# A change to a kernel

A Trainium2 kernel in raw Bass. Each change is traced through the code before it is run; then its result is given, and at the end why.

## The inputs

From the reference program:

~~~python
D_MODEL = 1024
BATCH = 1
SEQ = 256
DEPTH = 4
DEC_BATCH = 8
DEC_SEQ = 8
PAST_LEN = 2048
PAGE_SIZE = 128
N_MIXERS = 4
EPS = 1e-6
CHUNK = 128
D_A = D_MODEL
A_GROUPS = 8
A_GDIM = D_A // A_GROUPS
POOL_WINDOWS = (2, 4, 8, 16)
POOL_GROUPS = len(POOL_WINDOWS)
POOL_GDIM = D_MODEL // POOL_GROUPS
POOL_BUF = max(POOL_WINDOWS) - 1
D_C = D_MODEL
CONV_WIDTH = 31
CONV_BUF = CONV_WIDTH - 1
GDN_HEADS = 8
GDN_DK = 128
GDN_DV = 128
GDN_CONV = 4
GDN_BUF = GDN_CONV - 1
GDN_QKV = GDN_HEADS * (2 * GDN_DK + GDN_DV)
GDN_CHUNK = 64
D_FF = 2816
FFN_CONV = 3
FFN_BUF = FFN_CONV - 1
N_A = (DEPTH + 3) // 4
N_B = (DEPTH + 2) // 4
N_C = (DEPTH + 1) // 4
N_D = DEPTH // 4
kernel_name = 'hybrid_chunkmlp_pool_conformer_gdn_step'
F32 = jnp.float32
~~~

The reference program's inputs, by name, type and shape:

~~~text
x_prompt: float32 [1, 256, 1024]
x_sample: float32 [8, 8, 1024]
state_pool: float32 [1, 8, 15, 1024]
state_conv: float32 [1, 8, 30, 1024]
state_gdn_conv: float32 [1, 8, 3, 3072]
state_gdn_S: float32 [1, 8, 8, 128, 128]
state_ffn_conv: float32 [4, 8, 2, 2816]
norm_mix_g: float32 [4, 1024]
norm_ffn_g: float32 [4, 1024]
norm_final_g: float32 [1024]
a_w_in: float32 [1, 1024, 2048]
a_b_in: float32 [1, 2048]
a_ln_g: float32 [1, 1024]
a_ln_b: float32 [1, 1024]
a_w_s: float32 [1, 8, 128, 128]
a_b_s: float32 [1, 8, 128]
a_w_out: float32 [1, 1024, 1024]
b_w_grp: float32 [1, 4, 256, 256]
b_scale: float32 [1, 1024]
c_w_pw1: float32 [1, 1024, 2048]
c_b_pw1: float32 [1, 2048]
c_w_dw: float32 [1, 31, 1024]
c_b_dw: float32 [1, 1024]
c_ln_g: float32 [1, 1024]
c_ln_b: float32 [1, 1024]
c_w_pw2: float32 [1, 1024, 1024]
c_b_pw2: float32 [1, 1024]
d_w_qkv: float32 [1, 1024, 3072]
d_w_conv: float32 [1, 4, 3072]
d_w_ab: float32 [1, 1024, 16]
d_dt_bias: float32 [1, 8]
d_a_log: float32 [1, 8]
d_w_g: float32 [1, 1024, 1024]
d_o_norm_g: float32 [1, 128]
d_w_out: float32 [1, 1024, 1024]
f_w_up: float32 [4, 1024, 5632]
f_w_dw: float32 [4, 3, 2816]
f_b_dw: float32 [4, 2816]
f_w_down: float32 [4, 2816, 1024]
~~~

## The kernel

This version passes the check below. Parts that the changes do not touch are left out, as marked.

~~~python
from contextlib import ExitStack
import concourse.bass as bass
from concourse import mybir
F32 = mybir.dt.float32
F32R = mybir.dt.float32r
ACT = mybir.ActivationFunctionType
ALU = mybir.AluOpType
P = 128
D = 1024
KT = D // P
SEQ, NB, DEC = 256, 8, 8
NT = SEQ + NB * DEC
# ... lines 13 to 19 left out
CONVW = 31
PETAPS = 14
POOLW = (2, 4, 8, 16)
CHUNK = 64
CHUNKS = SEQ // CHUNK
TW = 3 * P
HEADS = 8
# ... lines 27 to 29 left out
FW, PW, CW, QW = padded(2), padded(15), padded(30), padded(3)
def _columns():
    at, out = 0, {}
# ... lines 33 to 38 left out
COL, NCOL = _columns()
# ... lines 40 to 62 left out
def padded_at(h):
    return h + SEQ
class Steps:
    def __init__(self, eng, sem):
        self.eng, self.sem, self.n, self.off = eng, sem, 0, 0
    def mark(self, ins):
        ins.then_inc(self.sem, 1)
        self.n += 1
    def wait(self, but=0):
        self.eng.wait_ge(self.sem, self.off + (self.n - but))
    def enter(self, b, first, per):
        self.at, self.per = self.n, per
        self.off = b * per
        self.n -= first * per
# ... lines 77 to 81 left out
def trunk_kernel(nc, t, out, layers=DEPTH):
    ctx = ExitStack()
    with ctx:
        def sb(name, shape, dt=F32):
            return ctx.enter_context(nc.sbuf_tensor(name, shape, dt))
        def sem(name):
            return ctx.enter_context(nc.semaphore(name))
        bank = [ctx.enter_context(nc.psum_tensor(f"bank{i}", [P, 512], F32)) for i in range(8)]
        acc = bank[:4]
        stat = bank[4]
        mixb = bank[5:8]
# ... lines 93 to 104 left out
        R = sb("R", [P, NT])
# ... lines 106 to 111 left out
        fpad = [sb(f"fpad{i}", [P, QW]) for i in range(2)]
        ftap = [sb(f"ftap{i}", [P, QW]) for i in range(2)]
        fsil = [sb(f"fsil{i}", [P, QW]) for i in range(2)]
        fst = sb("fst", [P, 24 * 24])
        fnew = sb("fnew", [P, 24 * 27])
# ... lines 117 to 120 left out
        raw_full = [sem(f"raw_full{i}") for i in range(SLOTS)]
        hi_ready, lo_ready, unit_done = sem("hi_ready"), sem("lo_ready"), sem("unit_done")
        evac = sem("psum_evacuated")
        g_hi, g_ready = sem("g_hi"), sem("g_ready")
        sq_ready, ssq_ready = sem("sq_ready"), sem("ssq_ready")
        stat_done, std_ready = sem("stat_done"), sem("std_ready")
        h_mid, h_hi, h_ready = sem("h_mid"), sem("h_hi"), sem("h_ready")
        tap_ready, sil_ready = sem("tap_ready"), sem("sil_ready")
        hist_ready, tail_ready = sem("history_ready"), sem("tail_ready")
        par_in, x_in, fst_in, mix_in = sem("par_in"), sem("x_in"), sem("fst_in"), sem("mix_in")
        consts = sem("consts")
        dve_steps = sem("dve_steps")
        ln_sum, ln_stat, ln_std = sem("ln_sum"), sem("ln_stat"), sem("ln_std")
        gelu_done = sem("gelu_done")
        v_ready, vT_done, vtok_ready, mixed = sem("v_ready"), sem("vT_done"), sem("vtok_ready"), sem("mixed")
        mix_read = sem("mix_read")
        sig_ready, z_ready, ca_done = sem("sig_ready"), sem("z_ready"), sem("ca_done")
        conv_in, pool_in = sem("conv_in"), sem("pool_in")
        diag_ready, conv_done, conv_read = sem("diag_ready"), sem("conv_done"), sem("conv_read")
        gdn_in, rows_stored, rows_in = sem("gdn_in"), sem("rows_stored"), [sem("rows_in0"), sem("rows_in1")]
# ... lines 141 to 146 stand in the diff
        scores_ready, lt_ready, qt_ready = sem("scores_ready"), sem("lt_ready"), sem("qt_ready")
        kv_scaled, tt_ready, t_turned, t_ready = sem("kv_scaled"), sem("tt_ready"), sem("t_turned"), sem("t_ready")
        lt_done, b_ready, tb_done, inv_ready = sem("lt_done"), sem("b_ready"), sem("tb_done"), sem("inv_ready")
        w_done, u_done, w_ready = sem("w_done"), sem("u_done"), sem("w_ready")
        sv_done, vs_ready, vs_turned, vns_ready = sem("sv_done"), sem("vs_ready"), sem("vs_turned"), sem("vns_ready")
        vx_ready, sdec_ready, sx_done, ss_ready = sem("vx_ready"), sem("sdec_ready"), sem("sx_done"), sem("ss_ready")
        vn_ready, ws_done, su_done, s_ready = sem("vn_ready"), sem("ws_done"), sem("su_done"), sem("s_ready")
        o_done, osq_ready, osum_done, osd_ready = sem("o_done"), sem("osq_ready"), sem("osum_done"), sem("osd_ready")
        y_ready, y_stored, fout, stored = sem("y_ready"), sem("y_stored"), sem("fout"), sem("stored")
        def col(name, i=0):
            at = COL[name] + i if isinstance(i, int) else i + COL[name]
            return par[:, at:at + 1] if isinstance(at, int) else par[:, bass.ds(at, 1)]
        def tile_of(buf, m, width=NT):
            return buf[:, m * width:(m + 1) * width] if isinstance(m, int) else buf[:, bass.ds(m * width, width)]
        def prompt(ap):
            return ap[:, 0:SEQ]
        def sample(ap, b=NB):
            return ap[:, SEQ:NT].rearrange("p (b t) -> p b t", b=b)
        def in_pad(ap, h, first, n):
# ... lines 166 to 172 stand in the diff
        wbd = M[0:64, at + 1024:at + 1536]
        bsb = M[:, at + 1536:at + 2560]
        vtok = [M[:, at + 2560 + 384 * i:at + 2560 + 384 * (i + 1)] for i in range(2)]
        hp = [M[:, PW * i:PW * (i + 1)] for i in range(2)]
        lv = [M[:, PW * (2 + i):PW * (3 + i)] for i in range(2)]
        pst = M[:, 4 * PW:4 * PW + KT * NB * 15]
        pnew = M[:, 4 * PW + KT * NB * 15:4 * PW + KT * (2 * NB + 1) * 15]
        Z3 = M[:, 0:KT * NT]
        zpad = M[:, KT * NT:KT * NT + KT * CW]
        DVETAPS = CONVW - PETAPS
# ... lines 183 to 192 left out
        qk = place(2 * HEADS * NT)
# ... lines 194 to 200 left out
        kh, kb, qh, vf, kdec = two(TW), two(TW), two(TW), two(TW), two(TW)
        LT, TT, kw = two(TW), two(TW), two(TW)
        WQ = two(2 * NT)
        VN = two(CHUNKS * P)
        VNs = [ssq[:, 0:P], ssq[:, P:2 * P]]
        vsT = two(2 * NB * DEC)
        gate = [hb[:, :] for hb in hbuf]
        cols = place(3 * 5 * HEADS)
        dc = place(8)
        rqb, rkb, gcb = ([bx[x][:, NT * i:NT * (i + 1)] for x in range(2)] for i in range(3))
        beb = [a[:, :] for a in tmp]
        Tm = [bx[x][:, 0:TW] for x in range(2)]
        VX = bx
# ... lines 214 to 219 stand in the diff
        zeroed = [a[:, NT:TW] for a in (kh + vf)] + VN + VNs + [G1, RW, sq[0][:, NT:TW], sq[1][:, NT:TW]] \
            + [f[:, 0:3] for f in fpad]
        scr_g = nc.dram_tensor("scr_g", [HEADS, 2, NT], F32).ap()
        scr_n = nc.dram_tensor("scr_n", [2 * HEADS, NT], F32).ap()
        GDN_STORED = 18 + 1 + 2 * HEADS
        ZEROS = 11 + len(zeroed)
        BETA, GC, KDEC, EG = 0, 32, 64, 96
        C_BETA, C_GC, C_KDEC, C_EG, C_BEG = (HEADS * i for i in range(5))
        def tile3(ap):
            return ap.rearrange("p (n t) -> p n t", n=3)
        def bcast(ap, n, w):
            return ap.rearrange("p (n t) -> p n t", n=1).to_broadcast([P, n, w])
        def sampled(ap, n=DEC):
            return ap.rearrange("p (b t) -> p b t", b=NB)
        G_READY, RW_READY, RN_READY, ROWS_READY = 3, 4, 5, 6
        GT_READY, RW_READY_A = 5, 7
# ... lines 236 to 241 left out
        def _(sp):
            sp.dma_start(par[:, :], t["par"]).then_inc(par_in, 16)
            sp.dma_start(X[:, :], t["x"]).then_inc(x_in, 16)
            def load(name, l, b, k):
                u = b * 4 + (START[name, l] + k)
                if not isinstance(u, int) or u >= SLOTS:
                    sp.wait_ge(lo_ready, u - (SLOTS - 1))
                arr = t[name][l] if name[0] == "f" else t[name]
                if name == "f_down":
                    a, z = PARTS[k][0] * P, PARTS[k][1] * P
                    src = arr[b, :, a:z] if isinstance(b, int) else \
                        arr[bass.ds(b, 1), :, a:z].rearrange("a p n -> (a p) n")
                else:
                    z, a = arr.shape[-1], 0
                    src = arr[b * 4 + k, :, :] if isinstance(b, int) else \
# ... lines 257 to 263 left out
            def gdn_state_stores(b):
                for x in range(2):
# ... lines 266 to 268 left out
                    for name, buf in (("gdn_Sp", Sst[x]), ("gdn_Ss", SS[x])):
                        dst = out[name][h] if isinstance(h, int) else \
                            out[name][bass.ds(h, 1), :, :].rearrange("a p n -> (a p) n")
                        sp.dma_start(dst, buf).then_inc(stored, 16)
            def gdn_pair_loads(b):
                for k in range(SLOTS):
                    load("d_vg", 3, b, k)
                if isinstance(b, int):
# ... lines 277 to 279 left out
                for x in range(2):
                    h = b * 2 + x
                    if isinstance(b, int):
# ... lines 283 to 298 left out
            for name, l, n, w in phases:
                first = 0
                if name == "a_in":
                    for k in range(SLOTS):
                        load(name, l, 0, k)
                    first = 1
# ... lines 305 to 307 left out
                if name == "d_ab":
                    sp.wait_ge(unit_done, START["d_ab", 3])
                    sp.wait_ge(fout, 48)
                    sp.dma_start(dmask, t["d_mask"]).then_inc(gdn_in, 16)
                    sp.dma_start(fst[:, :], t["d_st"]).then_inc(gdn_in, 16)
                if name == "d_vg":
                    gdn_pair_loads(0)
                    with sp.Fori(1, 4) as b:
                        gdn_pair_loads(b)
                    continue
                if name == "d_out":
# ... lines 319 to 325 stand in the diff
                    if l > 0:
                        sp.wait_ge(fout, 16 * l)
                    sp.dma_start(fst[:, 0:FT * 16], t["f_st"][l]).then_inc(fst_in, 16)
                with sp.Fori(first, n // 4) as b:
                    for k in range(SLOTS):
                        load(name, l, b, k)
                if name == "f_up":
                    if l == 0:
                        sp.wait_ge(unit_done, START["f_up", 0] + 1)
                        sp.dma_start(out["chunk_v"], V3.rearrange("p (m t) -> p m t", t=NT)[:, :, 128:NT])\
# ... lines 336 to 339 left out
                    if l == 1:
                        sp.wait_ge(unit_done, START["f_up", 1] + 1)
                        sp.dma_start(out["pool"], pnew).then_inc(stored, 16)
                        if layers > 2:
                            sp.wait_ge(stored, 32)
                            for m in range(KT):
                                sp.dma_start(in_pad(tile_of(zpad, m, CW), 30, 0, 30), t["c_st"][m])\
                                    .then_inc(conv_in, 16)
                    if l == 2:
                        sp.wait_ge(unit_done, START["f_up", 2] + 1)
                        for m in range(KT):
                            z = tile_of(zpad, m, CW)
                            sp.dma_start(out["conv_p"][m], z[:, SEQ:SEQ + 30]).then_inc(stored, 16)
                            sp.dma_start(out["conv_s"][m], in_pad(z, 30, DEC, 30)).then_inc(stored, 16)
                        if layers > 3:
                            sp.wait_ge(stored, 32 + 16 * 16)
                if name == "f_down":
                    sp.wait_ge(tail_ready, (l + 1) * FT)
                    sp.dma_start(out["ffn"][l], fnew[:, 0:FT * 18]).then_inc(fout, 16)
            for m in range(KT):
                sp.wait_ge(y_ready, m + 1)
                sp.dma_start(out["y"][:, m * NT:(m + 1) * NT], tile_of(X, m)).then_inc(y_stored, 16)
            sp.wait_ge(y_stored, 16 * KT)
            sp.wait_ge(fout, 16 * layers)
            sp.wait_ge(stored, 16 * (1, 2, 18, GDN_STORED)[layers - 1])
        @block.gpsimd
        def _(pool):
# ... lines 367 to 372 left out
            for i in range(2):
                pool.memset(fpad[i][:, :], 0.0).then_inc(consts, 1)
            def split_lo(u, k, w):
                pool.wait_ge(hi_ready, u + 1)
                if not isinstance(u, int) or u >= SLOTS:
                    pool.wait_ge(unit_done, u - (SLOTS - 1))
                pool.tensor_tensor(wlo[k][:, 0:w], raw[k][:, 0:w], whi[k][:, 0:w].bitcast(F32),
                                   ALU.subtract).then_inc(lo_ready, 1)
            def conv_body(b):
                for i in range(2):
# ... lines 383 to 387 left out
                    at = m * CONVW + (COL["c_dw"] + DVETAPS)
# ... lines 389 to 392 left out
            def gdn_pair(b):
# ... lines 394 to 408 left out
                for x in range(2):
                    h = b * 2 + x
                    pool.wait_ge(sv_done, h + 1)
                    last = sampled(eg[x][:, SEQ:NT])[:, :, DEC - 1:DEC].to_broadcast([P, NB, P])
                    pool.tensor_tensor(sampled(SS[x]), sampled(SS[x]), last, ALU.mult).then_inc(sdec_ready, 1)
# ... lines 414 to 419 left out
            for name, l, n, w in phases:
                u0, first = START[name, l], 0
                if name == "a_in":
                    for k in range(4):
                        split_lo(k, k, w)
                    first = 1
# ... lines 426 to 431 left out
                if name == "d_out":
                    first = 1
# ... lines 434 to 462 left out
        def _(pe):
            def unit(u, k, hh, hl, dst, tiles, start=True, stop=True, ready=None):
                pe.wait_ge(hi_ready, u + 1)
                pe.wait_ge(lo_ready, u + 1)
                for n, kt in enumerate(tiles):
# ... lines 468 to 473 left out
                    ins = nc.tensor.matmul(dst, wl, h, start=False, stop=stop and n == len(tiles) - 1)
# ... lines 475 to 531 left out
            def v_transposes(g):
# ... lines 533 to 535 left out
                v, dst = tile_of(V3, g), mixb[g % 2]
# ... lines 537 to 539 left out
            def position_mix(g):
# ... lines 541 to 543 left out
                vt, w, dst = vtok[g % 2], wsT[:, g * 128:(g + 1) * 128], mixb[2]
# ... lines 545 to 559 left out
            if layers > 2:
                u0 = START["c_pw1", 2]
                def conv_taps_of(m, i):
# ... lines 563 to 566 left out
                    z, at = tile_of(zpad, m, CW), padded_at(30)
                    zs = z[:, at:at + NB * 38].rearrange("p (b t) -> p b t", b=NB)
                    for part in range(2):
                        for n in range(PETAPS):
                            k = DVETAPS + n
                            src = zs[:, :, k:k + DEC] if part else z[:, k:k + SEQ]
                            dst = sample(mixb[i]) if part else prompt(mixb[i])
                            ins = nc.tensor.matmul(dst, diag[i][:, n * P:(n + 1) * P], src,
                                                   start=n == 0, stop=n == PETAPS - 1)
                    ins.then_inc(conv_done, 1)
# ... lines 577 to 592 left out
            if layers > 3:
                u0 = START["d_ab", 3]
                pe.wait_ge(evac, u0)
# ... lines 596 to 599 left out
                def l2_sum(n, i):
                    pe.wait_ge(l2sq_ready, n + 1)
                    for c in range(3):
                        at = n + 16 * c
                        dst = mixb[0][:, at:at + 1] if isinstance(at, int) else mixb[0][:, bass.ds(at, 1)]
                        ins = nc.tensor.matmul(dst, sq[i][:, c * P:(c + 1) * P], ones[:, 0:1], start=True, stop=True)
                    ins.then_inc(l2sums, 1)
                def turn(dst, src, n=3, w=P):
                    for c in range(n):
                        ins = nc.tensor.transpose(dst[0:w, c * P:(c + 1) * P], src[:, c * w:(c + 1) * w], ident[:, :])
                    return ins
                u0 = START["d_qk", 3]
                for k in range(4):
                    in_unit(u0 + k, k)
                    if k == 0:
                        pe.wait_ge(ab_v, G_READY)
                        turn(mixb[1], G1).then_inc(ab_t, 1)
                    if k == 3:
                        l2_sum(0, 0)
                pe.wait_ge(ab_a, GT_READY)
                for c in range(3):
                    ins = nc.tensor.matmul(mixb[2][:, c * P:(c + 1) * P], gT[:, c * P:(c + 1) * P],
                                           mincl[:, c * P:(c + 1) * P], start=True, stop=True)
                ins.then_inc(ab_t, 1)
                with pe.Fori(1, 4) as b:
# ... lines 625 to 631 left out
                pe.wait_ge(ab_a, RW_READY_A)
                turn(mixb[1], RW).then_inc(ab_t, 1)
                pe.wait_ge(ab_v, RN_READY)
                turn(mixb[2], rnc, w=16).then_inc(ab_t, 1)
                def gdn_pair(b):
                    u0 = START["d_vg", 3]
                    if not isinstance(b, int):
# ... lines 639 to 645 left out
                    for x in range(2):
                        h, (ba, bb, bc, bd) = b * 2 + x, bank[4 * x:4 * x + 4]
                        if x == 0:
                            pe.wait_ge(evac, b * 4 + (u0 + 4))
                            if isinstance(b, int):
                                pe.wait_ge(ab_v, ROWS_READY)
                                pe.wait_ge(std_ready, 7)
                        pe.wait_ge(kb_ready, h + 1)
                        for c in T3:
                            nc.tensor.matmul(T(ba, c, (P, P, 64)[c]), T(kh[x], c), T(kb[x], c, (P, P, 64)[c]),
                                             start=True, stop=True)
                        for c in T3:
                            ins = nc.tensor.matmul(T(bb, c, (P, P, 64)[c]), T(kh[x], c), T(qh[x], c, (P, P, 64)[c]),
# ... lines 659 to 665 stand in the diff
                        turn(bank[4 * x], TT[x]).then_inc(t_turned, 1)
                    for lev in range(5):
                        n = 3 if lev < 2 else 2
                        for x in range(2):
                            ba = bank[4 * x]
                            if lev == 0:
                                pe.wait_ge(t_ready, b * 2 + (x + 1))
                            else:
                                pe.wait_ge(inv_ready, b * 10 + (2 * (lev - 1) + x + 1))
                            for c in range(n):
                                ins = nc.tensor.matmul(T(ba, c), T(LT[x], c), T(Tm[x], c), start=True, stop=True)
                            ins.then_inc(lt_done, 1)
                        for x in range(2):
# ... lines 679 to 682 left out
                            for c in range(n):
                                ins = nc.tensor.matmul(T(bc, c), T(Bm[x], c), T(TT[x], c), start=True, stop=True)
                            if lev < 4:
                                for c in range(n):
                                    ins = nc.tensor.matmul(T(bb, c), T(TT[x], c), T(Bm[x], c), start=True, stop=True)
                            ins.then_inc(tb_done, 1)
                    for x in range(2):
                        ba, bb, bc, bd = bank[4 * x:4 * x + 4]
                        pe.wait_ge(inv_ready, b * 10 + (9 + x))
                        for c in T3:
                            w = (P, P, 64)[c]
                            ins = nc.tensor.matmul(T(ba, c, w), T(kw[x], c), T(TT[x], c, w), start=True, stop=True)
                        ins.then_inc(w_done, 1)
                        nc.tensor.matmul(T(bb, 0), T(TT[x], 0), T(vp[x], 0), start=True, stop=True).then_inc(u_done, 1)
                    for x in range(2):
# ... lines 698 to 705 left out
                        for s_ in range(NB):
                            rhs = WQ[x].rearrange("p (n t) -> p n t", n=2)[:, :, SEQ + s_ * DEC:SEQ + (s_ + 1) * DEC]
                            dst = bd[:, SEQ:TW].rearrange("p (n t) -> p n t", n=2)[:, :, s_ * DEC:(s_ + 1) * DEC]
                            nc.tensor.matmul(dst, SS[x][:, s_ * P:(s_ + 1) * P], rhs, start=s_ == 0, stop=False)
                        nc.tensor.matmul(bd[:, NT:TW], T(vp[x], 2), TT[x][:, SEQ:NT], start=False, stop=True)\
                            .then_inc(sv_done, 1)
                    for c in range(1, CHUNKS):
# ... lines 713 to 725 left out
                        for x in range(2):
# ... lines 727 to 730 left out
                            ins = nc.tensor.matmul(bd[:, lo:lo + CHUNK], T(VN[x], c), QT[x][:, lo:lo + CHUNK],
# ... lines 732 to 736 left out
                            if c == CHUNKS - 1:
                                ins.then_inc(o_done, 1)
# ... lines 739 to 757 left out
        def _(act):
            def split_hi(u, full, k, w):
                act.wait_ge(raw_full[k], full)
                if not isinstance(u, int) or u >= SLOTS:
                    act.wait_ge(unit_done, u - (SLOTS - 1))
                nc.scalar.activation(whi[k][:, 0:w], raw[k][:, 0:w], ACT.Copy).then_inc(hi_ready, 1)
# ... lines 764 to 772 left out
            def separate(index):
                if not isinstance(index, int):
                    act.wait_ge(par_in, 16)
# ... lines 776 to 799 left out
            def up_body(l, b, first=False, last=False):
                u0, h0 = START["f_up", l], htile(l, True)
                for i in range(2):
# ... lines 803 to 811 left out
                    nc.scalar.activation(mixb[i][:, 0:FW - 2], mixb[i][:, 0:FW - 2], ACT.Silu,
                                         bias=col("f", j * 4 + (l * FT * 4 + 3))).then_inc(sil_ready, 1)
                    new = tile_of(fnew, j, 18).rearrange("p (b t) -> p b t", b=NB + 1)
                    nc.scalar.activation(new, tails(fpad[i], 2), ACT.Copy).then_inc(tail_ready, 1)
# ... lines 816 to 848 left out
            for n in range(16):
# ... lines 850 to 852 left out
                act.wait_ge(evac, n + 1)
                nc.scalar.activation(tile_of(V3 if n < 8 else U3, n % 8), tmp[n % 2][:, :],
                                     ACT.Gelu_apprx_tanh, bias=col("a_b", (8 + n) % 16)).then_inc(gelu_done, 1)
            std(ln_stat, 2, ln_std)
            for g in range(KT):
# ... lines 858 to 860 left out
                nc.scalar.activation(vtok[g % 2][:, 0:256], mixb[g % 2][:, 0:256], ACT.Copy)
                nc.scalar.activation(vtok[g % 2][0:64, 256:384], mixb[g % 2][0:64, 256:384], ACT.Copy)\
# ... lines 863 to 874 left out
            if layers > 2:
                u0 = START["c_pw1", 2]
                def glu_body(b, first=False):
                    for i in range(2):
                        m = b * 2 + i
                        ahead(u0, b, 2 * i, UNIT)
                        if first and i == 0:
                            std(stat_done, 5, std_ready)
                        ahead(u0, b, 2 * i + 1, UNIT)
                        act.wait_ge(evac, b * 4 + (u0 + 2 * i + 2))
                        separate(m)
                        nc.scalar.activation(tmb[i][:, :], tmb[i][:, :], ACT.Sigmoid,
                                             bias=col("c_b1", m * 2 + 1)).then_inc(sig_ready, 1)
                glu_body(0, True)
                with act.Fori(1, 3) as b:
# ... lines 890 to 892 left out
                for m in range(KT):
                    h0 = htile(2, False)
                    act.wait_ge(ca_done, m + 1)
                    act.wait_ge(h_ready, h0 + m - 1)
                    nc.scalar.activation(hbuf[m % 2][:, :], tmp[m % 2][:, :], ACT.Silu,
                                         scale=col("c_lg", m), bias=col("c_lb", m)).then_inc(h_mid, 1)
                    hidden_hi(h0 + m, m, m % 2)
                out_phase("c_pw2", 2)
                ffn(2)
            if layers > 3:
                for q in range(4):
                    ahead(START["d_ab", 3], 0, q, 0)
# ... lines 905 to 923 stand in the diff
                act.wait_ge(consts, ZEROS)
                act.wait_ge(ab_v, 1)
                nc.scalar.activation(RW[0:32, 0:NT], AB[0:32, 0:NT], ACT.Sigmoid).then_inc(ab_a, 1)
                act.wait_ge(ab_v, 2)
                nc.scalar.activation(KD[:, 0:NT], KD[:, 0:NT], ACT.Exp, scale=-1.0).then_inc(ab_a, 1)
                act.wait_ge(ab_a, 2)
# ... lines 930 to 938 stand in the diff
                    split_hi(u0 + k, 16 * (u0 // 4 + 1), k, UNIT)
                act.wait_ge(ab_v, RW_READY)
                nc.scalar.activation(RW[EG:EG + 32, 0:NT], G1[EG:EG + 32, 0:NT], ACT.Exp).then_inc(ab_a, 1)
                nc.scalar.activation(RW[KDEC:KDEC + 32, 0:NT], KD[KDEC:KDEC + 32, 0:NT], ACT.Exp).then_inc(ab_a, 1)
                act.wait_ge(l2sums, 16)
                ns = mixb[0][:, 0:48].rearrange("p (c two) -> p c two", two=2)
                rs = rnc.rearrange("p (c two) -> p c two", two=2)
                nc.scalar.activation(rs[:, :, 0], ns[:, :, 0], ACT.Sqrt, scale=float(P), bias=dc[:, 1:2]).then_inc(ab_a, 1)
                nc.scalar.activation(rs[:, :, 1], ns[:, :, 1], ACT.Sqrt, bias=eps[:, 0:1]).then_inc(ab_a, 1)
                act.wait_ge(ab_t, 3)
                nc.scalar.activation(cols.rearrange("p (n f h) -> p n f h", n=3, f=5)[:, :, 0:4, :],
                                     mixb[1][:, 0:TW].rearrange("p (n f h) -> p n f h", n=3, f=4)[:, :, :, 0:HEADS],
                                     ACT.Copy).then_inc(ab_a, 1)
                def gdn_pair(b):
                    u0 = START["d_vg", 3]
                    for x in range(2):
                        h = b * 2 + x
                        act.wait_ge(conv_taps, h + 17)
                        nc.scalar.activation(fsil[x][:, 0:QW - 3], ftap[x][:, 0:QW - 3], ACT.Tanh).then_inc(tanh_ready, 1)
                        act.wait_ge(evac, b * 4 + (u0 + 2 * x + 2))
                        nc.scalar.activation(gtanh[x], gate[x], ACT.Tanh).then_inc(tanh_ready, 1)
# ... lines 960 to 964 left out
                    for x in range(2):
                        act.wait_ge(t_turned, b * 2 + (x + 1))
                        nc.scalar.activation(Tm[x], bank[4 * x][:, 0:TW], ACT.Copy).then_inc(t_ready, 1)
                    for k in range(4):
                        split_hi(b * 4 + (u0 + 4 + k), b * 16 + 16 * (u0 // 4 + 2), k, UNIT)
                    for x in range(2):
                        act.wait_ge(w_done, b * 2 + (x + 1))
                        nc.scalar.activation(WQ[x][:, NT:2 * NT], bank[4 * x][:, 0:NT], ACT.Copy, scale=-1.0)\
# ... lines 973 to 983 left out
                with act.Fori(1, 4) as b:
# ... lines 985 to 990 left out
        def _(dve):
            S = Steps(dve, dve_steps)
            vec = nc.vector
            def hidden_lo(t_, kt, i):
                dve.wait_ge(h_hi, t_ + 1)
                vec.tensor_tensor(tile_of(Hl, kt), hbuf[i][:, :], tile_of(Hh, kt).bitcast(F32),
                                  ALU.subtract).then_inc(h_ready, 1)
            def residual(e, m, i, first):
# ... lines 999 to 1006 left out
                else:
                    dve.wait_ge(ssq_ready, m + e * KT)
                    vec.tensor_tensor(ssq[:, :], ssq[:, :], sq[i][:, 0:NT], ALU.add).then_inc(ssq_ready, 1)
            def factor(ready, value):
                dve.wait_ge(ready, value)
                S.mark(vec.reciprocal(R[:, :], sd[:, :]))
                S.wait()
# ... lines 1014 to 1017 left out
            def up_front(l, j, u, i):
                at, n = padded_at(2), FW - 2
                fp, ft = fpad[i], mixb[i]
                dve.wait_ge(unit_done, u + 1)
                dve.wait_ge(hist_ready, j + (l * FT + 1))
                S.mark(vec.tensor_tensor(fp[:, 2:at], prompt(acc[2 * i]), prompt(R), ALU.mult))
                vec.tensor_tensor(in_pad(fp, 2, 2, DEC), sample(acc[2 * i]), sample(R), ALU.mult).then_inc(evac, 1)
                dve.wait_ge(evac, u + 1)
                S.wait()
                w = j * 4 + l * FT * 4
                S.mark(vec.tensor_scalar(ft[:, 0:n], fp[:, 0:n], col("f", w), None, ALU.mult))
                S.wait()
                S.mark(vec.scalar_tensor_tensor(out=ft[:, 0:n], in0=fp[:, 1:n + 1], scalar=col("f", w + 1),
                                                in1=ft[:, 0:n], op0=ALU.mult, op1=ALU.add))
                S.wait()
                vec.scalar_tensor_tensor(out=ft[:, 0:n], in0=fp[:, 2:n + 2], scalar=col("f", w + 2),
                                         in1=ft[:, 0:n], op0=ALU.mult, op1=ALU.add).then_inc(tap_ready, 1)
            def up_mid(l, j, i):
                dve.wait_ge(sil_ready, j + (l * FT + 1))
                dve.wait_ge(evac, j * 2 + (START["f_up", l] + 2))
                at, h_ = padded_at(2), mixb[i]
# ... lines 1039 to 1149 left out
            if layers > 1:
# ... lines 1151 to 1153 left out
                h0, at = htile(1, False), padded_at(15)
                for m in range(KT):
# ... lines 1156 to 1163 left out
                    S.wait()
                    new = tile_of(pnew, m, 135)
# ... lines 1166 to 1168 left out
                    while size <= w:
                        dst = lv[n % 2]
                        S.mark(vec.tensor_tensor(dst[:, size - 1:PW], src[:, size - 1:PW],
                                                 src[:, size - 1 - size // 2:PW - size // 2], ALU.add))
                        S.wait()
# ... lines 1174 to 1181 left out
                    S.wait()
# ... lines 1183 to 1189 left out
            if layers > 2:
                factor(std_ready, 5)
                u0, at = START["c_pw1", 2], padded_at(30)
                dve.wait_ge(conv_in, 16 * KT)
                dve.wait_ge(consts, 11)
                def glu_body(b, first=False):
                    for i in range(2):
                        m = b * 2 + i
                        u = b * 4 + (u0 + 2 * i)
                        dve.wait_ge(unit_done, u + 1)
                        if not first:
                            dve.wait_ge(z_ready, m - 1)
                        vec.tensor_tensor(tmp[i][:, :], acc[2 * i][:, 0:NT], R[:, :], ALU.mult).then_inc(evac, 1)
                        dve.wait_ge(unit_done, u + 2)
                        vec.tensor_tensor(tmb[i][:, :], acc[2 * i + 1][:, 0:NT], R[:, :], ALU.mult).then_inc(evac, 1)
                        dve.wait_ge(sig_ready, m + 1)
                        z = tile_of(zpad, m, CW)
                        zs = z[:, at:at + NB * 38].rearrange("p (b t) -> p b t", b=NB)
                        S.mark(vec.scalar_tensor_tensor(out=z[:, 30:at], in0=prompt(tmp[i]), scalar=col("c_b1", m * 2),
                                                        in1=prompt(tmb[i]), op0=ALU.add, op1=ALU.mult))
                        vec.scalar_tensor_tensor(out=zs[:, :, 30:38], in0=sample(tmp[i]), scalar=col("c_b1", m * 2),
                                                 in1=sample(tmb[i]), op0=ALU.add, op1=ALU.mult).then_inc(z_ready, 1)
                        dve.wait_ge(z_ready, m + 1)
                        S.wait()
                        o = tile_of(Z3, m)
                        for k in range(DVETAPS):
                            w = col("c_dw", m * CONVW + k)
                            parts = ((prompt(o), z[:, k:k + SEQ]), (sample(o), zs[:, :, k:k + DEC]))
                            for dst, src in parts:
                                if k == 0:
                                    ins = vec.tensor_scalar(dst, src, w, col("c_bdw", m), ALU.mult, ALU.add)
                                else:
                                    S.wait(1)
                                    ins = vec.scalar_tensor_tensor(out=dst, in0=src, scalar=w, in1=dst,
                                                                   op0=ALU.mult, op1=ALU.add)
                                S.mark(ins)
                        if not (first and i == 0):
                            conv_sum(m - 1, 1 - i)
                def conv_sum(m, i):
                    dve.wait_ge(conv_done, m + 1)
                    S.wait()
                    z = tile_of(Z3, m)
                    vec.tensor_tensor(z, z, mixb[i][:, 0:NT], ALU.add).then_inc(conv_read, 1)
                    dve.wait_ge(conv_read, m + 1)
                    layernorm_sum(m, isinstance(m, int) and m == KT - 1, z)
                glu_body(0, True)
                with dve.Fori(1, 4) as b:
                    S.enter(b, 1, 2 * (2 + 2 * DVETAPS))
# ... lines 1238 to 1245 left out
                for m in range(KT):
                    if m >= 2:
                        dve.wait_ge(h_mid, h0 + m - 1)
                    vec.tensor_tensor(tmp[m % 2][:, :], tile_of(Z3, m), R[:, :], ALU.mult).then_inc(ca_done, 1)
                    if m >= 1:
                        hidden_lo(h0 + m - 1, m - 1, (m - 1) % 2)
                hidden_lo(h0 + 7, 7, 1)
                out_phase("c_pw2", 2, lambda m, ps, x: vec.scalar_tensor_tensor(
                    out=x, in0=ps, scalar=col("c_b2", m), in1=x, op0=ALU.add, op1=ALU.add))
                ffn(2)
            if layers > 3:
                factor(std_ready, 7)
# ... lines 1258 to 1264 stand in the diff
                dve.wait_ge(evac, START["d_ab", 3] + 4)
                vec.tensor_scalar(XG[:, 0:NT], AB[:, 0:NT], col("d_dt"), None, ALU.add).then_inc(ab_v, 1)
# ... lines 1267 to 1273 stand in the diff
                    S.wait()
# ... lines 1275 to 1282 stand in the diff
                    new = tile_of(fnew, st, 27)
                    S.mark(vec.tensor_copy(new[:, 0:3], fp[:, SEQ:SEQ + 3]))
                    S.mark(vec.tensor_copy(sampled(new[:, 3:27]), in_pad(fp, 3, DEC, 3)))
                    for c in range(1, 4):
                        S.wait(2 if c == 1 else 0)
                        ins = vec.scalar_tensor_tensor(out=ft[:, 0:n], in0=fp[:, c:n + c], scalar=col("d_cw", st * 4 + c),
                                                       in1=ft[:, 0:n], op0=ALU.mult, op1=ALU.add)
# ... lines 1290 to 1296 stand in the diff
                    rest = [a[:, at:at + NB * 11].rearrange("p (b t) -> p b t", b=NB)[:, :, 0:DEC]
# ... lines 1298 to 1319 stand in the diff
                for a, n, w in ((0, CHUNKS, CHUNK), (SEQ, NB, DEC)):
                    g = G1[:, a:a + n * w].rearrange("p (n t) -> p n t", n=n)
                    S.mark(vec.tensor_tensor(KD[:, a:a + n * w].rearrange("p (n t) -> p n t", n=n),
# ... lines 1323 to 1333 stand in the diff
                S.mark(vec.tensor_copy(RN[0:16, 0:NT], mixb[2][0:16, 0:NT]))
                dve.wait_ge(ab_a, 10)
                S.wait()
                c3 = tile3(cols)
                vec.tensor_tensor(c3[:, :, C_BEG:C_BEG + HEADS], c3[:, :, C_BETA:C_BETA + HEADS],
                                  c3[:, :, C_EG:C_EG + HEADS],
# ... lines 1340 to 1345 stand in the diff
                        return c3[:, :, name + h:name + h + 1] if isinstance(h, int) else c3[:, :, bass.ds(h + name, 1)]
# ... lines 1347 to 1366 stand in the diff
                            k_ = h + (c * 5 * HEADS + C_GC)
                            sc = cols[:, k_:k_ + 1] if isinstance(h, int) else cols[:, bass.ds(k_, 1)]
                            ins = vec.tensor_scalar(dec[x][:, a:z], gcb[x][:, a:z], sc, 0.0, ALU.subtract, ALU.min)
                            if c < 2:
                                S.mark(ins)
                        ins.then_inc(diff_ready, 1)
                    for x in range(2):
                        h, (ba, bb, bc, bd) = b * 2 + x, bank[4 * x:4 * x + 4]
                        dve.wait_ge(kk_done, h + 1)
                        dve.wait_ge(decay_ready, h + 1)
                        S.wait()
# ... lines 1378 to 1381 left out
                        for dst, src, name in ((vp[x], bd, C_BETA), (kw[x], bc, C_BEG), (kdec[x], bc, C_KDEC)):
                            ins = vec.tensor_tensor(tile3(dst), tile3(src[:, 0:TW]), column(name, h).to_broadcast([P, 3, P]),
                                                    ALU.mult)
                            if name == C_KDEC:
                                ins.then_inc(kv_scaled, 1)
                            else:
                                S.mark(ins)
                    for x in range(2):
# ... lines 1390 to 1392 left out
                        S.wait()
# ... lines 1394 to 1409 left out
                    for c in range(CHUNKS):
# ... lines 1411 to 1418 left out
                        for x in range(2):
# ... lines 1420 to 1423 left out
                            else:
                                at = c * CHUNK + CHUNK - 1
                                dve.wait_ge(s_ready, b * 8 + (2 * (c - 1) + x + 1))
                                vec.scalar_tensor_tensor(out=Sst[x], in0=Sst[x], scalar=eg[x][:, at:at + 1], in1=bc[:, 0:P],
                                                         op0=ALU.mult, op1=ALU.add).then_inc(s_ready, 1)
                        for x in range(2):
                            h = b * 2 + x
                            if c == 0:
                                dve.wait_ge(sv_done, h + 1)
                                vec.tensor_copy(vsT[x], bank[4 * x + 3][:, SEQ:TW]).then_inc(vs_ready, 1)
# ... lines 1434 to 1448 left out
                    for x in range(2):
# ... lines 1450 to 1452 left out
                        S.wait()
# ... lines 1454 to 1557 left out
def lay_in(r):
    import numpy as np
    def whole(a, shape):
        return np.ascontiguousarray(a).reshape(shape).astype(np.float32, copy=False)
    y = r["y"].reshape(P, KT, NT).transpose(2, 1, 0).reshape(NT, D)
    cv = r["chunk_v"].transpose(2, 1, 0).reshape(192, D)
# ... lines 1564 to 1590 left out
~~~

## The check

Each version is built for the chip and then run in the instruction-level simulator with its race detector on. The run must end, and the outputs must be finite and agree with the reference within bounds. A version can fail by a data race, a semaphore race, a deadlock, NaN or inf, wrong values, a read of memory that it has not written, or a refusal by the build. The simulator fills memory that was never written with NaN and refuses most reads of bytes that still belong to an earlier tile.

## Change 1, to the kernel above

~~~diff
--- before.py
+++ after.py
@@ -141,6 +141,7 @@
         states_in = [sem("states_in0"), sem("states_in1")]
         conv_taps, tanh_ready, silu_ready = sem("conv_taps"), sem("tanh_ready"), sem("silu_ready")
         l2sq_ready, l2sums = sem("l2sq_ready"), sem("l2sums")
+        qk_ready, qk_hist, qk_tail = sem("qk_ready"), sem("qk_history"), sem("qk_tail")
         ab_v, ab_a, ab_t = sem("ab_vector"), sem("ab_scalar"), sem("ab_tensor")
         kq_ready, kb_ready, qe_ready, eg_ready = sem("kq_ready"), sem("kb_ready"), sem("qe_ready"), sem("eg_ready")
         diff_ready, decay_ready, kk_done, kv_turned = sem("diff_ready"), sem("decay_ready"), sem("kk_done"), sem("kv_turned")
@@ -166,7 +167,7 @@
             at = padded_at(h)
             return ap[:, at:at + NB * (h + DEC)].rearrange("p (b t) -> p b t", b=NB)[:, :, first:first + n]
         def tails(ap, h):
-            return ap[:, SEQ:SEQ + (NB + 1) * (h + DEC)].rearrange("p (b t) -> p b t", b=NB + 1)[:, :, 0:h]
+            return ap[:, SEQ - DEC:SEQ - DEC + (NB + 1) * (h + DEC)].rearrange("p (b t) -> p b t", b=NB + 1)[:, :, DEC:DEC + h]
         V3, U3 = M[:, 0:KT * NT], M[:, KT * NT:2 * KT * NT]
         at = 2 * KT * NT
         wsT = M[:, at:at + 1024]
@@ -214,6 +215,7 @@
         Bm, vp = kb, qh
         dec, QT, eg = fsil, [a[:, 0:NT] for a in ftap], tmb
         gtanh = [a[:, 0:NT] for a in sq]
+        ftq = [stat[:, 0:QW], mixb[0][:, 64:64 + QW]]
         AB, XG, G1, RW, RN = kh[0], kh[1], LT[0], LT[1], TT[0]
         gT, KD = TT[1], kw[0]
         rnc = kw[1][:, 0:48]
@@ -319,7 +321,8 @@
                     for k in range(SLOTS):
                         load(name, l, 0, k)
                     first = 1
-                    sp.wait_ge(silu_ready, 24)
+                    sp.wait_ge(silu_ready, 8)
+                    sp.wait_ge(qk_tail, 16)
                     sp.dma_start(out["gdn_conv"], fnew[:, :]).then_inc(stored, 16)
                     gdn_state_stores(3)
                 if name == "f_up":
@@ -659,7 +662,7 @@
                                                    start=True, stop=True)
                         ins.then_inc(kk_done, 1)
                         turn(bc, kh[x])
-                        pe.wait_ge(silu_ready, h + 17)
+                        pe.wait_ge(silu_ready, h + 1)
                         turn(bd, vf[x]).then_inc(kv_turned, 1)
                     for x in range(2):
                         pe.wait_ge(tt_ready, b * 2 + (x + 1))
@@ -905,19 +908,32 @@
                 std(stat_done, 7, std_ready)
                 u0 = START["d_qk", 3]
                 def square(n, i):
-                    act.wait_ge(silu_ready, n + 1)
-                    if not isinstance(n, int) or n >= 2:
-                        act.wait_ge(l2sums, n - 1)
                     separate(n)
                     nc.scalar.activation(sq[i][:, 0:NT], tile_of(qk, n), ACT.Square).then_inc(l2sq_ready, 1)
-                def qk_body(b, first=False):
+                def qk_history(n, st, i):
+                    nc.scalar.activation(in_pad(fpad[i], 3, 0, 3), sampled(tile_of(fst, st, 24)),
+                                         ACT.Copy).then_inc(qk_hist, 1)
+                def qk_body(b, first=False, last=False):
                     for k in range(4):
                         n, i = b * 4 + k, k % 2
-                        act.wait_ge(conv_taps, n + 1)
-                        nc.scalar.activation(fsil[i][:, 0:QW - 3], ftap[i][:, 0:QW - 3], ACT.Tanh).then_inc(tanh_ready, 1)
+                        st = b * 6 + (k // 2 * 3 + k % 2)
+                        if not first or k:
+                            act.wait_ge(qk_ready, n)
+                            if not isinstance(n, int) or n >= 3:
+                                act.wait_ge(l2sums, n - 2)
                         split_hi(b * 4 + (u0 + k + 3), b * 16 + 16 * ((u0 + k + 3) // 4 + 1), (k + 3) % 4, UNIT)
                         if not first or k:
                             square(n - 1, 1 - i)
+                        act.wait_ge(conv_taps, n + 1)
+                        separate(n)
+                        at = padded_at(3)
+                        rest = ftq[i][:, at:at + NB * 11].rearrange("p (b t) -> p b t", b=NB)[:, :, 0:DEC]
+                        nc.scalar.activation(prompt(tile_of(qk, n)), ftq[i][:, 0:SEQ], ACT.Silu)
+                        nc.scalar.activation(sample(tile_of(qk, n)), rest, ACT.Silu).then_inc(qk_ready, 1)
+                        new = tile_of(fnew, st, 27).rearrange("p (b t) -> p b t", b=NB + 1)
+                        nc.scalar.activation(new, tails(fpad[i], 3), ACT.Copy).then_inc(qk_tail, 1)
+                        if not (last and k >= 2):
+                            qk_history(n + 2, st + 3, i)
                         if first and k == 1:
                             act.wait_ge(ab_t, 1)
                             nc.scalar.activation(gT, mixb[1][:, 0:TW], ACT.Copy).then_inc(ab_a, 1)
@@ -930,9 +946,16 @@
                 nc.scalar.activation(KD[:, 0:NT], KD[:, 0:NT], ACT.Ln, bias=ones[:, 0:1]).then_inc(ab_a, 1)
                 nc.scalar.activation(dc[:, 0:1], col("d_al"), ACT.Exp).then_inc(ab_a, 1)
                 split_hi(u0 + 2, 16 * (u0 // 4 + 1), 2, UNIT)
+                act.wait_ge(gdn_in, 32)
+                act.wait_ge(fout, 48)
+                qk_history(0, 0, 0)
+                qk_history(1, 1, 1)
                 qk_body(0, True)
-                with act.Fori(1, 4) as b:
+                with act.Fori(1, 3) as b:
                     qk_body(b)
+                qk_body(3, last=True)
+                act.wait_ge(qk_ready, 16)
+                act.wait_ge(l2sums, 14)
                 square(15, 1)
                 u0 = START["d_vg", 3]
                 for k in range(3, 4):
@@ -1258,7 +1281,8 @@
                 dve.wait_ge(consts, ZEROS)
                 dve.wait_ge(gdn_in, 32)
                 cw = par[:, COL["d_cw"]:COL["d_cw"] + 96]
-                S.mark(vec.tensor_scalar(cw, cw, 0.5, None, ALU.mult))
+                cv = cw.rearrange("p (h j c) -> p h j c", j=3, c=4)[:, :, 2, :]
+                S.mark(vec.tensor_scalar(cv, cv, 0.5, None, ALU.mult))
                 S.mark(vec.memset(dc[:, 1:2], P * EPS))
                 dve.wait_ge(unit_done, START["d_ab", 3] + 4)
                 vec.tensor_tensor(AB[:, 0:NT], acc[0][:, 0:NT], R[:, :], ALU.mult).then_inc(evac, 4)
@@ -1267,7 +1291,24 @@
                 dve.wait_ge(ab_v, 1)
                 vec.scalar_tensor_tensor(out=KD[:, 0:NT], in0=XG[:, 0:NT], scalar=-1.0, in1=XG[:, 0:NT],
                                          op0=ALU.mult, op1=ALU.max).then_inc(ab_v, 1)
-                def conv_front(u, k, i, st, between=None):
+                def qk_front(u, n, k, i, st):
+                    at, w = padded_at(3), QW - 3
+                    fp, ft = fpad[i], ftq[i][:, 0:w]
+                    dve.wait_ge(unit_done, u + 1)
+                    dve.wait_ge(qk_hist, n + 1)
+                    S.mark(vec.tensor_tensor(fp[:, 3:at], prompt(acc[k]), prompt(R), ALU.mult))
+                    vec.tensor_tensor(in_pad(fp, 3, 3, DEC), sample(acc[k]), sample(R), ALU.mult).then_inc(evac, 1)
+                    dve.wait_ge(evac, u + 1)
+                    S.wait()
+                    S.mark(vec.tensor_scalar(ft, fp[:, 0:w], col("d_cw", st * 4), None, ALU.mult))
+                    for c in range(1, 4):
+                        S.wait()
+                        ins = vec.scalar_tensor_tensor(out=ft, in0=fp[:, c:w + c], scalar=col("d_cw", st * 4 + c),
+                                                       in1=ft, op0=ALU.mult, op1=ALU.add)
+                        if c < 3:
+                            S.mark(ins)
+                    ins.then_inc(conv_taps, 1)
+                def v_front(u, k, i, st):
                     at, n = padded_at(3), QW - 3
                     fp, ft = fpad[i], ftap[i]
                     dve.wait_ge(unit_done, u + 1)
@@ -1275,8 +1316,6 @@
                     S.mark(vec.tensor_copy(in_pad(fp, 3, 0, 3), sampled(tile_of(fst, st, 24))))
                     S.mark(vec.tensor_tensor(fp[:, 3:at], prompt(acc[k]), prompt(R), ALU.mult))
                     vec.tensor_tensor(in_pad(fp, 3, 3, DEC), sample(acc[k]), sample(R), ALU.mult).then_inc(evac, 1)
-                    if between:
-                        between()
                     dve.wait_ge(evac, u + 1)
                     S.wait()
                     S.mark(vec.tensor_scalar(ft[:, 0:n], fp[:, 0:n], col("d_cw", st * 4), None, ALU.mult))
@@ -1290,7 +1329,7 @@
                         if c < 3:
                             S.mark(ins)
                     ins.then_inc(conv_taps, 1)
-                def silu_out(n, i, dst):
+                def silu_out(i, dst):
                     at = padded_at(3)
                     S.mark(vec.scalar_tensor_tensor(out=prompt(dst), in0=fsil[i][:, 0:SEQ], scalar=1.0,
                                                     in1=ftap[i][:, 0:SEQ], op0=ALU.add, op1=ALU.mult))
@@ -1298,22 +1337,16 @@
                             for a in (fsil[i], ftap[i])]
                     vec.scalar_tensor_tensor(out=sample(dst), in0=rest[0], scalar=1.0, in1=rest[1],
                                              op0=ALU.add, op1=ALU.mult).then_inc(silu_ready, 1)
-                def qk_body(b, first=False):
+                def qk_body(b):
                     u0 = START["d_qk", 3]
                     for k in range(4):
-                        n = b * 4 + k
-                        def last_silu():
-                            dve.wait_ge(tanh_ready, n)
-                            silu_out(n - 1, 1 - k % 2, tile_of(qk, n - 1))
-                        conv_front(b * 4 + (u0 + k), k, k % 2, b * 6 + (k // 2 * 3 + k % 2),
-                                   None if first and k == 0 else last_silu)
+                        qk_front(b * 4 + (u0 + k), b * 4 + k, k, k % 2, b * 6 + (k // 2 * 3 + k % 2))
                 dve.wait_ge(ab_a, 4)
                 S.mark(vec.scalar_tensor_tensor(out=KD[:, 0:NT], in0=XG[:, 0:NT], scalar=0.0, in1=KD[:, 0:NT],
                                                 op0=ALU.max, op1=ALU.add))
                 S.wait()
                 vec.tensor_scalar(G1[:, 0:NT], KD[:, 0:NT], dc[:, 0:1], -1.0, ALU.mult, ALU.mult).then_inc(ab_v, 1)
-                dve.wait_ge(fout, 48)
-                qk_body(0, True)
+                qk_body(0)
                 dve.wait_ge(ab_t, 2)
                 S.mark(vec.tensor_copy(G1[:, 0:NT], mixb[2][:, 0:NT]))
                 S.wait()
@@ -1323,11 +1356,9 @@
                                              g[:, :, w - 1:w].to_broadcast([P, n, w]), g, ALU.subtract))
                 vec.tensor_copy(RW[GC:GC + 32, 0:NT], G1[GC:GC + 32, 0:NT]).then_inc(ab_v, 1)
                 with dve.Fori(1, 4) as b:
-                    S.enter(b, 1, 4 * 8)
+                    S.enter(b, 1, 4 * 4)
                     qk_body(b)
                 S.leave(1, 3)
-                dve.wait_ge(tanh_ready, 16)
-                silu_out(15, 1, tile_of(qk, 15))
                 dve.wait_ge(ab_a, 9)
                 vec.reciprocal(rnc, rnc).then_inc(ab_v, 1)
                 dve.wait_ge(ab_t, 4)
@@ -1340,6 +1371,7 @@
                                   ALU.mult).then_inc(ab_v, 1)
                 dve.wait_ge(ab_v, ROWS_READY)
                 dve.wait_ge(rows_stored, 48)
+                dve.wait_ge(qk_tail, 16)
                 def gdn_pair(b):
                     u0 = START["d_vg", 3]
                     def column(name, h):
@@ -1347,20 +1379,20 @@
                     for x in range(2):
                         h = b * 2 + x
                         st = b * 6 + (x * 3 + 2)
-                        conv_front(b * 4 + (u0 + 2 * x), 2 * x, x, st)
+                        v_front(b * 4 + (u0 + 2 * x), 2 * x, x, st)
                         dve.wait_ge(unit_done, b * 4 + (u0 + 2 * x + 2))
                         vec.scalar_tensor_tensor(out=gate[x], in0=acc[2 * x + 1][:, 0:NT], scalar=0.5, in1=R[:, :],
                                                  op0=ALU.mult, op1=ALU.mult).then_inc(evac, 1)
                     for x in range(2):
                         h = b * 2 + x
-                        dve.wait_ge(tanh_ready, b * 4 + (16 + 2 * (x + 1)))
-                        silu_out(None, x, vf[x])
+                        dve.wait_ge(tanh_ready, b * 4 + 2 * (x + 1))
+                        silu_out(x, vf[x])
                         S.mark(vec.scalar_tensor_tensor(out=gate[x], in0=gtanh[x], scalar=1.0, in1=gate[x],
                                                         op0=ALU.add, op1=ALU.mult))
                         dve.wait_ge(rows_in[x], b * 48 + 48)
                         S.mark(vec.tensor_tensor(kh[x][:, 0:NT], tile_of(qk, h * 2 + 1), rkb[x], ALU.mult))
                         vec.tensor_tensor(qh[x][:, 0:NT], tile_of(qk, h * 2), rqb[x], ALU.mult).then_inc(kq_ready, 1)
-                        dve.wait_ge(silu_ready, h + 17)
+                        dve.wait_ge(silu_ready, h + 1)
                         S.wait()
                         for c in range(3):
                             a, z = c * P, min((c + 1) * P, NT)
~~~

### Trace

1. Hunks, in order.
 - Semaphores `qk_ready`, `qk_hist`, `qk_tail` are added.
 - `tails` gets a new base, `SEQ - DEC`, and slice `DEC:DEC + h`.
 - `ftq` = `stat[:, 0:QW]` (bank 4) and `mixb[0][:, 64:64 + QW]` (bank 5) is added.
 - SP waits on `silu_ready` 8 and `qk_tail` 16 before storing `fnew`.
 - PE waits `silu_ready` at `h + 1`.
 - ACT: q/k Tanh becomes Silu from `ftq` into `qk`; ACT also copies tails and histories; the last body is peeled.
 - DVE: only the v weights are halved; `qk_front` keeps its taps in PSUM; `v_front` and `silu_out` change form; `S.enter` uses 4 marks per unit; a `qk_tail` 16 wait is added; the `tanh_ready` and `silu_ready` offsets drop.

2. Does `tails` stay in bounds and pick the same bytes? For h=3 it starts at 248 with pitch 11 and takes 8:11. Block 0 gives 256..258 and block b gives 256+11b. The old form gave 256+11b, 0:3. Its end is 248+99 = 347, which is QW = 3+256+88. For h=2 the starts are 256+10b both ways. The values are unchanged.

3. Is `ftq` legal? QW is 347, and 64+347 = 411 fp32, inside 512. Each tap has `in0=fp` in SBUF, and those for c=1 to 3 have `in1=ft` in PSUM, so at most one PSUM tensor input. The writes are fp32. ACT reads PSUM and writes SBUF. Legal.

4. Counts. `qk_front` marks the prompt product, the `tensor_scalar`, and c=1,2: four per unit, sixteen per body, matching `S.enter(b, 1, 4 * 4)`. `tanh_ready` now comes from v and the gate only: pair b, x needs b*4+2(x+1), two increments per head, as the ACT code gives. `silu_ready` gets one per head: h+1 for PE and DVE, 8 at the end for SP. Consistent.

5. Does the weight scaling agree? `cv` picks j=2 of 24 = 8×3 stripes. v uses st = b*6 + x*3 + 2, so j=2. q/k use j=0,1 with true Silu and unhalved weights. The old formula (tanh(x/2)+1)·x/2 is the same function.

6. Histories. n=0 and n=1 are written before the body, after `gdn_in` 32, `fout` 48 and the ZEROS wait. Step n writes n+2 with st+3: k=0 gives 0→3 and k=2 gives 3→6, the next body's first stripe. With b=3 and k≥2 nothing is written, so the total is 16, and `qk_hist` n+1 is met for n=15. `qk_history(n+2)` overwrites `fpad[i]` after `conv_taps` n+1, so the DVE reads are finished. It writes offsets 0:3 of blocks while the tail copy reads 8:11. Closed by `act.wait_ge(conv_taps, n + 1)`.

7. Can the waits lock? At ACT step n≥3 there is `l2sums` ≥ n-2, meaning `l2_sum(n-3)`. For n=3, PE issues `l2_sum(0, 0)` after unit 3. Unit 3 needs the hi split issued at ACT step 0, and square(0) is issued at step 1. No printed cycle appears. For n=15, `l2sums` 13 needs square(12), issued at step 13. Then 14 needs square(13), issued at step 14. The loop's PE lines 625-631 are left out; with 16 sums in total and a lag of three they fit.

8. `sq[i]`: square(n-1) at step n follows `l2sums` n-2, so `l2_sum(n-3)` of the same parity is finished. `qk` is written by ACT, and square(n-1) waits `qk_ready` n. DVE reads of `qk` in the pair follow `qk_tail` 16, the instruction behind the last Silu on ACT's FIFO queue.

9. `ftq[0]` in bank 4: who else touches `stat`? Its last reader is `std(stat_done, 7, std_ready)` on ACT, and DVE passes `factor(std_ready, 7)` first. Reuse for n+2 follows `qk_hist` n+3, which ACT increments after its reads for n. The later use of bank 4 by x=1 of a pair comes after DVE's `qk_tail` wait through the k/q chain. Bank 4 is ordered.

10. `ftq[1]` in bank 5: who else writes `mixb[0]`? PE does: `l2_sum` writes `mixb[0][:, at:at + 1]` with at = n + 16c, columns 0..47. The bytes are disjoint from 64..410, but the bank and all the quadrants are shared. The Trainium skill (PSUM page) says TensorE writing while VectorE or ScalarE accesses the same bank × quadrant collides, even at disjoint columns, and that guarding is by bank, not address.

11. What orders them for n=3? PE issues unit 3, then `l2_sum(0, 0)`, which waits only `l2sq_ready` ≥ 1, met at ACT step 1. DVE's `qk_front` for n=3 waits unit_done of unit 3 and `qk_hist` ≥ 4. That fourth increment is the history issued at the end of ACT step 1, before step 3's `l2sums` wait. So DVE's `tensor_scalar` into `mixb[0][:, 64:...]` and the PE matmuls into `mixb[0][:, 0]`, `[16]`, `[32]` both become free after unit 3, with no edge between them. The ACT `l2sums` wait at step 3 protects ACT's own read from `l2_sum(0)`; DVE never waits `l2sums`.

12. The ACT side at n=3: Silu reads bank 5 after `conv_taps` 4. With the lag of three, `l2_sum(1)` comes after unit 4 and needs `l2sq_ready` 2, met by square(1) at step 2. Unit 4 goes into acc[0], freed by unit 0's evac, and its split was issued at ACT step 1. So PE may write bank 5 during DVE's taps or ACT's reads for n=3. Does step 3's wait cover it? It asks only for `l2sums` ≥ 1.

13. Is it only theoretical? For n=5, DVE is delayed: between bodies it waits `ab_t` 2 and does the G1, KD and RW operations. PE can meanwhile proceed, its accumulators already evacuated, up to unit 6, and issue its sums as squares become available. Four dependent tap operations of 344 elements plus two ACT reads cover a large part of each odd unit, and there are eight odd units. An overlap in time is likely even if the detector judges by time. Judged by ordering, it exists on every schedule.

14. Does anything hidden remove it? The omitted PE loop lines are unchanged and could not wait on the new `qk_ready`. The n=3 case has its PE side printed in full except for the body of `in_unit`, which precedes the sum. The edge is missing there.

15. Weighing: values, counts, history order and shapes hold. The one open fault is the shared bank 5 between PE's norm sums and the odd-unit taps of DVE and ACT's Silu. It is absent only if the check goes purely by bytes. The forecast is an unordered PSUM bank access, first around unit 3 of `d_qk`.

Verdict before the run: it fails with a data race (chance of passing: 33 in 100).

### Result

The version failed with a data race.

~~~text
PsumBankConflict: PSUM bank conflict (core 0): PE WRITE(bank5) and the earlier Activation READ(bank5) both use PSUM bank 5, partitions 0-31, and nothing orders them: the earlier instruction is Activation instruction #763 and engine PE is only synchronized with Activation instructions through #761.
Prior Instruction I-9050 : ACT Activation out=[dt.float32@M_set+576:[[10984, 128], [1, 64]]] in=[dt.float32@bank5_set+323:[[512, 128], [11, 8], [1, 8]], 0, 1, 0] func=ActivationFunctionType.Silu  update:S[qk_ready]++1
Current Instruction I-5611 :  PE Matmult wait:S[l2sq_ready]>=1 out=[dt.float32@bank5_set:[[512, 128], [1, 1]]] in=[dt.float32@ones_set:[[128, 128], [1, 1]], dt.float32@sq0_set:[[384, 128], [1, 128]]] start_tensor_calc=True stop_tensor_calc=True tile_size=(128, 128) tile_position=(0, 0) 
~~~

## Trying a fix

Steps 10 and 11 found it: bank 5. The message meets it at tile 1: offset 576 is 320 + 256, its sample Silu (#763), while PE's `l2sq_ready` 1 reaches only #761. Moving the sums to `mixb[1]`, ordered around `gT` and the norm reads, keeps both tap buffers.

~~~diff
--- before.py
+++ after.py
@@ -604,6 +604,6 @@
                     pe.wait_ge(l2sq_ready, n + 1)
                     for c in range(3):
-                        at = n + 16 * c
-                        dst = mixb[0][:, at:at + 1] if isinstance(at, int) else mixb[0][:, bass.ds(at, 1)]
+                        at = n + (16 * c + 384)
+                        dst = mixb[1][:, at:at + 1] if isinstance(at, int) else mixb[1][:, bass.ds(at, 1)]
                         ins = nc.tensor.matmul(dst, sq[i][:, c * P:(c + 1) * P], ones[:, 0:1], start=True, stop=True)
                     ins.then_inc(l2sums, 1)
@@ -619,6 +619,6 @@
                         turn(mixb[1], G1).then_inc(ab_t, 1)
                     if k == 3:
+                        pe.wait_ge(ab_a, GT_READY)
                         l2_sum(0, 0)
-                pe.wait_ge(ab_a, GT_READY)
                 for c in range(3):
                     ins = nc.tensor.matmul(mixb[2][:, c * P:(c + 1) * P], gT[:, c * P:(c + 1) * P],
@@ -633,5 +633,5 @@
                 l2_sum(15, 1)
                 pe.wait_ge(ab_v, RW_READY)
-                pe.wait_ge(ab_a, RW_READY_A)
+                pe.wait_ge(ab_a, 9)
                 turn(mixb[1], RW).then_inc(ab_t, 1)
                 pe.wait_ge(ab_v, RN_READY)
@@ -965,5 +965,5 @@
                 nc.scalar.activation(RW[KDEC:KDEC + 32, 0:NT], KD[KDEC:KDEC + 32, 0:NT], ACT.Exp).then_inc(ab_a, 1)
                 act.wait_ge(l2sums, 16)
-                ns = mixb[0][:, 0:48].rearrange("p (c two) -> p c two", two=2)
+                ns = mixb[1][:, 384:432].rearrange("p (c two) -> p c two", two=2)
                 rs = rnc.rearrange("p (c two) -> p c two", two=2)
                 nc.scalar.activation(rs[:, :, 0], ns[:, :, 0], ACT.Sqrt, scale=float(P), bias=dc[:, 1:2]).then_inc(ab_a, 1)
~~~

Bank 5 then holds only odd taps in this phase. In bank 6, columns 384 to 431 are free; the `gT` read precedes every sum, and both square roots precede the `RW` transpose. Neither moved wait needs a later PE instruction, so no cycle appears. The remaining risk is another unordered access that the first conflict hid, or a left-out line that names the sums' old bank. A pass is more likely than not. Chance of passing: 72 in 100.

The patched version passed the check.

The run confirms that the patch cures the fault: the norm sums leave bank 5, and the waits order them against the other printed users of bank 6. Both `ftq` buffers stay. It gives up some freedom: `l2_sum(0, 0)` now waits for the `gT` copy, and the `RW` transpose for both square roots. Neither wait was tested alone, and the patched version was not run on a chip.

## Why change 1 failed

The deciding rule is that two engines on one bank and quadrant need an order even when their columns are disjoint; the check applies it, and the Trainium skill's PSUM page states it. Before the change the taps stood in SBUF `ftap`, so they never touched bank 5. On a chip an overlap raises `PSUM_COLLISION` and spoils reads, by the same page. How often the accesses would overlap was not run.

The trace in hindsight. The forecast was right. Step 10 decided it, and holds: bank 5 is shared despite disjoint columns. Steps 11 and 12 followed n = 3, giving DVE's taps against `l2_sum(0, 0)`. The message names an earlier partner, ACT's Silu read for n = 1, left open by the same `l2sq_ready` wait. Step 12's "`l2_sum(1)` comes after unit 4" and step 7's fit of the loop rest on left-out PE lines. Step 14 leaned on the unprinted body of `in_unit`. The result settles the doubts of steps 13 and 15: the check goes by ordering, not by time, and by bank, not by bytes. The patched version keeps bank 4 for `ftq[0]`, in line with step 9.

To carry over. When a change moves scratch into spare columns of a PSUM bank, list every engine's access to that whole bank and find an order between each two accesses that are on different engines and share a quadrant; check too whether a producer's semaphore fires before the same engine's later reads of the bank.
